# A change to a kernel

A Trainium2 kernel in Tile for eight cores. Each change is traced through the code before it is run; then its result is given, and at the end why.

## The inputs

From the reference program:

~~~python
D_MODEL = 1024
BATCH = 1
SEQ = 256
DEPTH = 1
HEAD_DIM = 64
N_HEADS_NA = 8
N_HEADS_DIL = 8
D_NA = N_HEADS_NA * HEAD_DIM
D_DIL = N_HEADS_DIL * HEAD_DIM
D_MIX = D_NA + D_DIL
GRID_W = 64
NA_ROWS_MAX = 8
NA_COLS = 16
DIL_CONFIGS = ((128, 1), (512, 4), (2048, 16))
Q_BLOCK = 128
PEER_HEADS = 8
PEER_NKEYS = 128
PEER_N = PEER_NKEYS * PEER_NKEYS
PEER_DKEY = 256
PEER_TOPK = 16
PEER_TOKEN_BLOCK = 128
EPS = 1e-6
kernel_name = "hybrid_na_dilated_peer_block"
_drawn_inputs = setup_float32
def setup_float32(seed: int = 0) -> dict:
    key = jax.random.key(0)
    ks = jax.random.split(key, 16)
    f32 = jnp.float32
    L, D = DEPTH, D_MODEL
    def nrm(k, shape, std):
        return jax.random.normal(k, shape, f32) * std
    return {
        "x": nrm(ks[0], (BATCH, SEQ, D), 1.0),
        "c": nrm(ks[1], (BATCH, D), 1.0),
        "ada_w": nrm(ks[2], (L, D, 6 * D), 0.5 * D ** -0.5),
        "ada_b": nrm(ks[3], (L, 6 * D), 0.01),
        "norm1_g": 1.0 + nrm(ks[4], (L, D), 0.02),
        "w_in": nrm(ks[5], (L, D, 3 * D_MIX), D ** -0.5),
        "na_rpb": nrm(ks[6], (L, N_HEADS_NA, 2 * NA_ROWS_MAX - 1, 2 * NA_COLS - 1), 0.1),
        "out_norm_na_g": 1.0 + nrm(ks[7], (L, D_NA), 0.02),
        "out_norm_dil_g": 1.0 + nrm(ks[8], (L, D_DIL), 0.02),
        "w_out": nrm(ks[9], (L, D_MIX, D), D_MIX ** -0.5),
        "norm2_g": 1.0 + nrm(ks[10], (L, D), 0.02),
        "peer_wq": nrm(ks[11], (L, D, PEER_HEADS * PEER_DKEY), D ** -0.5),
        "peer_subkeys": nrm(ks[12], (L, 2, PEER_NKEYS, PEER_DKEY // 2), (PEER_DKEY // 2) ** -0.5),
        "peer_u": nrm(ks[13], (L, PEER_N, D), D ** -0.5),
        "peer_v": nrm(ks[14], (L, PEER_N, D), 1.0),
        "final_g": 1.0 + nrm(ks[15], (D,), 0.02),
    }
def setup_float32(seed=0):
    import zlib
    import numpy as np
    out = dict(_drawn_inputs(seed))
    spreads = {}
    factors = {'norm1_g': 4.169,
     'na_rpb': 2.865,
     'out_norm_na_g': 69.623,
     'out_norm_dil_g': 71.765,
     'final_g': 23.04,
     'norm2_g': 17.964}
    for name, (base, spread) in spreads.items():
        noise = np.random.default_rng([zlib.crc32(name.encode()), seed]).standard_normal(out[name].shape)
        drawn = base * np.exp(spread * noise) if base else spread * noise
        out[name] = __import__('jax').numpy.asarray(drawn.astype(out[name].dtype))
    for name, factor in factors.items():
        out[name] = (out[name] * factor).astype(out[name].dtype)
    return out
def setup_inputs():
    return {k: jnp.asarray(v).astype(jnp.bfloat16) for k, v in setup_float32(0).items()}
~~~

## The kernel

This version passes the check below. Parts that the changes do not touch are left out, as marked.

~~~python
from contextlib import ExitStack
import numpy as np
import ml_dtypes
import concourse.bass as bass
import concourse.tile as tile
from concourse import mybir
F32 = mybir.dt.float32
F16 = mybir.dt.float16
BF16 = mybir.dt.bfloat16
I32 = mybir.dt.int32
U16 = mybir.dt.uint16
AF = mybir.ActivationFunctionType
OP = mybir.AluOpType
AX = mybir.AxisListType
GROUPS = [list(range(8))]
NEG = -1.0e30
EPS = 1e-6
DIL_SCALE = 64.0
def input_shard_spec():
    eight = ("core_a", "core_b", "hbm")
    return {
        "c": (None, eight),
        "ada_w": (None, eight, None),
        "na_rpb": (None, eight, None, None),
        "peer_wq": (None, None, eight),
        "out_norm_na_g": (None, eight),
        "out_norm_dil_g": (None, eight),
    }
# ... lines 29 to 32 left out
    mult = (dist <= 64) * 1.0 + (dist % 4 == 0) + (dist % 16 == 0)
# ... lines 34 to 44 left out
def kernel(tc, ins, outs):
# ... lines 46 to 50 left out
    ET = mybir.EngineType
    def after(inst, dep, why="bulk load behind an exchange"):
        tc.add_manual_dep(inst.ins, dep.ins.name,
                          mybir.DependencyInfo(mybir.DependencyClass.Sync, mybir.DependencyReason.DATA), reason=why)
        return inst
    with ExitStack() as st:
        cst = st.enter_context(tc.sbuf_pool(name="cst", bufs=1))
        big = st.enter_context(tc.sbuf_pool(name="big", bufs=1))
        wk = st.enter_context(tc.sbuf_pool(name="wk", bufs=1))
# ... lines 60 to 62 left out
        psm = st.enter_context(tc.psum_pool(name="psm", bufs=2))
        psg = st.enter_context(tc.psum_pool(name="psg", bufs=2))
        st.enter_context(tc.manual_schedule(engines={ET.PE, ET.Activation, ET.DVE, ET.SP}))
        def exchange(dst, src, **pat):
            with tc.collective(replica_groups=GROUPS, shared_outs=[dst], sems=1) as cc:
                (recv,) = cc.sems
                inc = cc.remote_dma_broadcast_einops(dst, src, remote_sem=recv, **pat)
                cc.wait_inc(recv, inc, acquire=[dst])
        def exchanges(items):
            with tc.collective(replica_groups=GROUPS, shared_outs=[i[0] for i in items], sems=len(items)) as cc:
                incs = [cc.remote_dma_broadcast_einops(d, x, remote_sem=sem, **pat)
                        for (d, x, pat), sem in zip(items, cc.sems)]
                for (d, x, pat), sem, inc in zip(items, cc.sems, incs):
                    cc.wait_inc(sem, inc, acquire=[d])
        s.preload_act_table_set("natural_log_exp_and_others")
        ct = cst.tile([128, 1], BF16, name="ct")
        sy.dma_start(out=ct[:], in_=ins["c"].rearrange("o p -> p o"))
        subk = cst.tile([128, 2, 128], BF16, name="subk")
        xa = big.tile([128, 2, 1024], BF16, name="xa", tag="r1")
        sy.dma_start(out=xa[:, 0, :], in_=ins["x"][0][0:128, :])
        adaw = big.tile([128, 6144], BF16, name="adaw", tag="adaw")
# ... lines 84 to 86 left out
        vrow = cst.tile([56, 128], BF16, name="vrow")
        sy.dma_start(out=vrow[0:48, :], in_=ins["ada_b"].rearrange("o (k p) -> (o k) p", p=128))
        sy.dma_start(out=vrow[48:56, :], in_=ins["norm1_g"].rearrange("o (k p) -> (o k) p", p=128))
        win = big.tile([128, 8, 6, 64], BF16, name="win", tag="r3")
        wsrc = ins["w_in"].rearrange("o (k p) (c n) -> p (o k) c n", p=128, n=512)
        def load_win_b(a, b, k0, k1):
            return sy.dma_start(out=win[:, k0:k1, 2 * a + b, :], in_=wsrc[:, k0:k1, 3 * b + a, bass.ds(pid * 64, 64)])
        def load_win(a):
            for b in range(2):
                load_win_b(a, b, 0, 8)
        load_win_b(0, 0, 0, 8)
        load_win_b(0, 1, 0, 4)
        dif = cst.tile([128, 128], I32, name="dif")
        g.iota(dif[:], pattern=[[1, 128]], base=0, channel_multiplier=-1)
        sumi = cst.tile([128, 128], I32, name="sumi")
        g.iota(sumi[:], pattern=[[1, 128]], base=0, channel_multiplier=1)
        par = cst.tile([16, 128], I32, name="par")
        g.iota(par[:], pattern=[[0, 128]], base=0, channel_multiplier=1)
        zero = cst.tile([128, 256], BF16, name="zero")
        v.memset(zero[:], 0.0)
        def warm(n, pool=psg, tag="g"):
            wp = pool.tile([128, 256], F32, name="wp", tag=tag)
            for _ in range(n):
                pe.matmul(wp[:], lhsT=zero[:, 0:128], rhs=zero[:], start=True, stop=True)
        warm(6)
        identb = cst.tile([128, 128], BF16, name="identb")
        v.tensor_scalar(out=identb[:], in0=dif[:], scalar1=0, scalar2=None, op0=OP.is_equal)
        ident16 = cst.tile([128, 128], F16, name="ident16")
        v.tensor_copy(out=ident16[:], in_=identb[:])
        ones = cst.tile([128, 128], BF16, name="ones")
        v.memset(ones[:], 1.0 / 1024)
        epst = cst.tile([128, 1], F32, name="epst")
        v.memset(epst[:], EPS)
        ident64 = cst.tile([128, 128], F16, name="ident64")
        v.tensor_scalar(out=ident64[:], in0=ident16[:], scalar1=DIL_SCALE, scalar2=None, op0=OP.mult)
        vrowB = cst.tile([16, 128], BF16, name="vrowB")
        g.dma_start(out=vrowB[0:8, :], in_=ins["norm2_g"].rearrange("o (k p) -> (o k) p", p=128))
        g.dma_start(out=vrowB[8:16, :], in_=ins["final_g"].rearrange("(k p) -> k p", p=128))
        og = cst.tile([128, 1], BF16, name="og")
        g.dma_start(out=og[0:64, :], in_=ins["out_norm_na_g"].rearrange("o p -> p o"))
        g.dma_start(out=og[64:128, :], in_=ins["out_norm_dil_g"].rearrange("o p -> p o"))
        iota7 = cst.tile([128, 128], I32, name="iota7")
        g.iota(iota7[:], pattern=[[1, 128]], base=0, channel_multiplier=0)
        code = cst.tile([128, 78], I32, name="code")
# ... lines 131 to 133 left out
        iotaA = cst.tile([128, 16, 16], F16, name="iotaA")
        g.iota(iotaA[:], pattern=[[1, 16], [0, 16]], base=0, channel_multiplier=0,
               allow_small_or_imprecise_dtypes=True)
        sg = cst.tile([128, 1], F32, name="sg")
# ... lines 138 to 141 left out
        sc16 = cst.tile([128, 1], F16, name="sc16")
        v.tensor_tensor(out=sc16[:], in0=sg[:], in1=ct[:], op=OP.mult)
        def rpow(dst, ss):
            t = rot.tile(list(ss.shape), F32, name="lnt")
            s.activation(out=t[:], in_=ss, func=AF.Ln, bias=epst[0:ss.shape[0], :])
            s.activation(out=dst, in_=t[:], func=AF.Exp, scale=-0.5)
        def over_t(ap, n=8):
            return ap.unsqueeze(2).broadcast_to([128, n, 32])
        def over_k(ap, n=8):
            return ap.unsqueeze(1).broadcast_to([128, n, 32])
        warm(6, pst, "t")
        ssx = cst.tile([128, 2, 2], F32, name="ssx")
        ss1 = cst.tile([128, 2], F32, name="ss1")
        r0 = cst.tile([128, 2], F32, name="r0")
        diag = wk.tile([128, 2, 128], F16, name="diag")
        def modulate(lo, n, act=False):
            ps = psm.tile([128, n], F32, name="mps", tag="m")
            for f in range(n):
                fc = 128 * (lo + f)
                last = pe.matmul(ps[:, f:f + 1], lhsT=adaw[:, fc:fc + 128], rhs=sc16[:], start=True, stop=True)
            mine = wk.tile([128, n], F32, name="mymod%d" % lo)
            s.activation(out=mine[:], in_=ps[:], func=AF.Copy) if act else v.tensor_copy(out=mine[:], in_=ps[:])
            got = last
            parts = wk.tile([128, 8, n], F32, name="mod8_%d" % lo)
            return got, parts, (parts[:], mine[:], dict(repeat="R p f -> S p R f"))
        def modulate_pe(ps, lo, f0, f1):
            for f in range(f0, f1):
                fc = 128 * (lo + f)
                pe.matmul(ps[:, f:f + 1], lhsT=adaw[:, fc:fc + 128], rhs=sc16[:], start=True, stop=True)
        def mod_sum(dst, parts, lo, n):
            v.tensor_reduce(out=dst, in_=parts[:].rearrange("p r f -> p f r"), axis=AX.X, op=OP.add)
            return v.tensor_tensor(out=dst, in0=dst, in1=vec[:, lo:lo + n], op=OP.add)
        junk = big.tile([128, 2, 1024], BF16, name="junk", tag="wout")
        def squares(b):
            s.activation(out=junk[:, b, 0:512], in_=xa[:, b, 0:512], func=AF.Square, accum_out=ssx[:, b, 0:1])
            v.scalar_tensor_tensor(out=junk[:, b, 512:1024], in0=xa[:, b, 512:1024], scalar=1.0, in1=xa[:, b, 512:1024],
                                   op0=OP.mult, op1=OP.mult, accum_out=ssx[:, b, 1:2])
            v.tensor_tensor(out=ss1[:, b:b + 1], in0=ssx[:, b, 0:1], in1=ssx[:, b, 1:2], op=OP.add)
            s.activation(out=ss1[:, b:b + 1], in_=ss1[:, b:b + 1], func=AF.Ln, bias=epst[:], scale=1.0 / 1024)
            s.activation(out=r0[:, b:b + 1], in_=ss1[:, b:b + 1], func=AF.Exp, scale=-0.5)
        def diagonal(b):
            v.tensor_scalar(out=diag[:, b, :], in0=identb[:], scalar1=r0[:, b:b + 1], scalar2=None, op0=OP.mult)
        CK = range(8)
        xTp = [(psm if j % 2 == 0 else psg).tile([128, 2, 256], F32, name="xTp%d" % j, tag="s" if j % 2 == 0 else "g")
               for j in range(4)]
        def normed(b):
            for k in CK:
                pe.matmul(xTp[k // 2][:, k % 2, 128 * b:128 * b + 128], lhsT=xa[:, b, 128 * k:128 * k + 128],
                          rhs=diag[:, b, :], start=True, stop=True)
        squares(0)
        sel = cst.tile([16, 2, 128], BF16, name="sel")
        v.tensor_scalar(out=par[:], in0=par[:], scalar1=1, scalar2=None, op0=OP.bitwise_and)
        one8 = cst.tile([8, 128], BF16, name="one8")
        v.memset(one8[:], 1.0)
        for h in range(2):
            v.tensor_scalar(out=sel[:, h, :], in0=par[:], scalar1=h, scalar2=None, op0=OP.is_equal)
        v.tensor_scalar(out=sumi[:], in0=sumi[:], scalar1=127, scalar2=None, op0=OP.bitwise_and)
        flip = cst.tile([128, 128], BF16, name="flip")
        v.tensor_scalar(out=flip[:], in0=sumi[:], scalar1=63, scalar2=None, op0=OP.is_equal)
        blk = cst.tile([128, 2], BF16, name="blk")
        v.memset(blk[:, 0:2], 0.0)
        v.memset(blk[0:64, 0:1], 1.0 / 512)
        v.memset(blk[64:128, 1:2], 1.0 / 512)
        warm(7, psm, "m")
        diagonal(0)
        got_my, parts1, m_exchange = modulate(0, 16)
# ... lines 208 to 210 left out
        vec = cst.tile([128, 72], F32, name="vec")
        vps = pst.tile([128, 56], BF16, name="vps", tag="t")
        pe.transpose(vps[:], vrow[:], identb[0:56, 0:56])
        warm(5, psm, "m")
        modA = cst.tile([128, 16], F32, name="modA")
        v.tensor_copy(out=vec[:, 0:56], in_=vps[:])
        mod_sum(modA[:], parts1, 0, 16)
        diagonal(1)
        A1 = cst.tile([128, 8], F32, name="A1")
        v.scalar_tensor_tensor(out=A1[:], in0=modA[:, 8:16], scalar=1.0, in1=vec[:, 48:56], op0=OP.add, op1=OP.mult)
        normed(1)
        rpb = cst.tile([64, 7, 64], BF16, name="rpb")
# ... lines 223 to 226 left out
        bias = big.tile([128, 584], U16, name="bias", tag="bias")
# ... lines 228 to 233 left out
        wcol = cst.tile([128, 8, 128], BF16, name="wcol")
# ... lines 235 to 238 left out
        hT = big.tile([128, 8, 256], F16, name="hT", tag="r2")
        for k in CK:
            i = xTp[k // 2][:, k % 2, :]
            if (k // 2) % 2 == 0:
                hT_inst = v.tensor_scalar(out=hT[:, k, :], in0=i, scalar1=A1[:, k:k + 1], scalar2=modA[:, k:k + 1],
                                          op0=OP.mult, op1=OP.add)
            else:
                s.activation(out=hT[:, k, :], in_=i, func=AF.Identity, scale=A1[:, k:k + 1], bias=modA[:, k:k + 1])
        iotaT = cst.tile([128, 128, 16], F16, name="iotaT")
        iota_inst = g.iota(iotaT[:], pattern=[[1, 128], [0, 16]], base=0, channel_multiplier=0,
               allow_small_or_imprecise_dtypes=True)
        tc.add_manual_dep(iota_inst.ins, hT_inst.ins.name,
                          mybir.DependencyInfo(mybir.DependencyClass.NoSync, mybir.DependencyReason.DATA),
                          reason="not ahead of the exchanges")
        sps = [[(psm if h == 0 else psg).tile([128, 256], F32, name="sp%d%d" % (h, b), tag="s" if h == 0 else "g")
                for b in range(2)] for h in range(2)]
        pps = [psm.tile([128, 256], F32, name="pp%d" % j, tag="m") for j in range(2)]
        qk = [wk.tile([128, 256], F16, name="qk%d" % j) for j in range(2)]
        vv = wk.tile([128, 2, 128], F16, name="vv")
        oT = wk.tile([128, 256], F16, name="oT")
        def project(j, ks):
            for k in ks:
                pe.matmul(pps[j][:], lhsT=win[:, k, 2 * j:2 * j + 2, :].rearrange("p a b -> p (a b)"), rhs=hT[:, k, :],
                          start=(k == 0), stop=(k == 7))
        v_evac = [pst.tile([128, 128], F32, name="ppv", tag="t") for _ in range(2)]
        def project_v(b):
            for k in range(8):
                pe.matmul(v_evac[b][:], lhsT=hT[:, k, 128 * b:128 * b + 128],
                          rhs=win[:, k, 4:6, :].rearrange("p a b -> p (a b)"), start=(k == 0), stop=(k == 7))
        rpbm = cst.tile([64, 7, 64], BF16, name="rpbm")
        v.tensor_tensor(out=rpbm[:], in0=rpb[:], in1=namask[0:64, :].unsqueeze(1).broadcast_to([64, 7, 64]), op=OP.add)
        project(0, (0, 2, 1, 3, 4, 6))
        project(1, (0, 2, 1, 3))
        project(0, (5, 7))
        s.activation(out=qk[0][:], in_=pps[0][:], func=AF.Copy, scale=0.125)
        project(1, (4, 6, 5, 7))
        v.tensor_copy(out=qk[1][:], in_=pps[1][:])
        for b in range(2):
            pe.matmul(sps[1][b][:], lhsT=ident64[:], rhs=dilb[:, b, :], start=True, stop=False)
        for b in range(2):
            for half in range(2):
                lo = 3 - 2 * b - half
                pe.matmul(sps[0][b][64 * half:64 * half + 64, :], lhsT=flip[0:64, 0:64],
                          rhs=rpbm[:, lo:lo + 4, :].rearrange("p a b -> p (a b)"), start=True, stop=False)
        for h in (1, 0):
            for b in range(2):
                pe.matmul(sps[h][b][:], lhsT=qk[0][64 * h:64 * h + 64, 128 * b:128 * b + 128],
                          rhs=qk[1][64 * h:64 * h + 64, :], start=False, stop=True)
        for b in range(2):
            project_v(b)
        ps_, sms = {}, {}
        for h in (1, 0):
            for b in range(2):
                mx = wk.tile([128, 1], F32, name="mx%d%d" % (h, b))
                v.tensor_reduce(out=mx[:], in_=sps[h][b][:], axis=AX.X, op=OP.max, negate=True)
                p = wk.tile([128, 256], F16, name="p%d%d" % (h, b))
                sm = wk.tile([128, 1], F32, name="sm%d%d" % (h, b))
                s.activation(out=p[:], in_=sps[h][b][:], func=AF.Exp, bias=mx[:], accum_out=sm[:])
                ps_[h, b], sms[h, b] = p, sm
        def recip(h, b):
            v.reciprocal(out=sms[h, b][:], in_=sms[h, b][:])
        def scale_p(h, b):
            p = ps_[h, b]
            v.tensor_scalar(out=p[:], in0=p[:], scalar1=sms[h, b][:], scalar2=None, op0=OP.mult)
        ogf = cst.tile([128, 1], F32, name="ogf")
        recip(1, 0)
# ... lines 305 to 312 left out
        for b in range(2):
            s.activation(out=vv[:, b, :], in_=v_evac[b][:], func=AF.Copy)
        ptp1 = psm.tile([128, 2, 2, 128], F16, name="ptp1", tag="m")
        ptp0 = [(psm, psg)[b].tile([128, 2, 128], F16, name="ptp0%d" % b, tag="mg"[b]) for b in range(2)]
        mod2 = psg.tile([128, 24], F32, name="mps", tag="g")
# ... lines 318 to 321 left out
        pTs = [wk.tile([128, 2, 2, 128], F16, name="pT%d" % h) for h in range(2)]
        s.activation(out=pTs[1][:], in_=ptp1[:], func=AF.Copy)
        for b in range(2):
            v.tensor_copy(out=pTs[0][:, b], in_=ptp0[b][:])
        mine_b = wk.tile([128, 24], F32, name="mymod16")
        s.activation(out=mine_b[:], in_=mod2[:], func=AF.Copy)
        parts2 = wk.tile([128, 8, 24], F32, name="mod8_16")
        m2_exchange = (parts2[:], mine_b[:], dict(repeat="R p f -> S p R f"))
        ops = psm.tile([128, 256], F32, name="ops", tag="s")
        for kb in range(2):
            pe.matmul(ops[64:128, :], lhsT=vv[:, kb, 64:128], rhs=pTs[1][:, :, kb, :], start=(kb == 0), stop=(kb == 1))
        for b in range(2):
            for kb in range(2):
                pe.matmul(ops[0:64, 128 * b:128 * b + 128], lhsT=vv[:, kb, 0:64], rhs=pTs[0][:, b, kb, :],
                          start=(kb == 0), stop=(kb == 1))
        v.tensor_scalar(out=oT[:], in0=ops[:], scalar1=ogf[:], scalar2=None, op0=OP.mult)
        vx = pst.tile([128, 272], BF16, name="vx", tag="t")
        pe.transpose(vx[:, 0:16], vrowB[:], identb[0:16, 0:16])
        for b in range(2):
            pe.transpose(vx[:, 16 + 128 * b:144 + 128 * b], xa[:, b, bass.ds(pid * 128, 128)], identb[:])
        sqo = wk.tile([128, 256], BF16, name="sqo")
        s.activation(out=sqo[:], in_=ops[:], func=AF.Square)
        s.activation(out=vec[:, 56:72], in_=vx[:, 0:16], func=AF.Copy)
        xcT = wk.tile([128, 256], BF16, name="xcT")
        s.activation(out=xcT[:], in_=vx[:, 16:272], func=AF.Copy)
        warm(2, pst, "t")
        ssp = psm.tile([2, 256], F32, name="ssp", tag="m")
        got_o = pe.matmul(ssp[:], lhsT=blk[:], rhs=sqo[:], start=True, stop=True)
        ssb = wk.tile([2, 256], BF16, name="ssb")
        v.tensor_copy(out=ssb[:], in_=ssp[:])
        oall = big.tile([128, 8, 256], F16, name="oall", tag="r0")
        ss16 = wk.tile([16, 256], BF16, name="ss16")
        exchanges([m2_exchange, (oall[:], oT[:], dict(repeat="R p f -> S p R f")),
                   (ss16[:], ssb[:], dict(repeat="R p f -> S (R p) f"))])
        skT = cst.tile([128, 2, 128], BF16, name="skT")
        skp = psm.tile([128, 2, 128], BF16, name="skp", tag="s")
        for j in range(2):
            pe.transpose(skp[:, j, :], subk[:, j, :], identb[:])
        v.tensor_copy(out=skT[:].rearrange("p q (m j) -> p j q m", j=2), in_=skp[:].rearrange("p j (q m) -> p j q m", q=2))
        Uq = [upl.tile([128, 4, 1024], BF16, name="uq") for _ in range(4)]
        us = ins["peer_u"].rearrange("o (a b) d -> a (o b) d", a=128)
        vs = ins["peer_v"].rearrange("o (a b) d -> a (o b) d", a=128)
        bulk = []
        def load_rows(dst, src, il, dep=None):
            d = sy.dma_start(out=dst[:, il % 4, :], in_=src[:, bass.ds(pid * 16 + il, 1), :])
            if dep is not None:
                after(d, dep)
            if len(bulk) >= 3:
                after(d, bulk[-3], "paced bulk load")
            bulk.append(d)
        wq = big.tile([128, 8, 256], BF16, name="wq", tag="wq")
# ... lines 373 to 376 left out
        UT = big.tile([128, 16, 8, 128], BF16, name="UT")
        gl = big.tile([128, 16, 256], F16, name="gl")
        done_t = [0]
        Vq = []
        def load_v(i):
            t = upl.tile([128, 4, 1024], BF16, name="uq")
            for il in range(4 * i, 4 * i + 4):
                load_rows(t, vs, il)
            Vq.append(t)
        wide = [True]
        uts = []
        def u_transposes_pe(il):
            done_t[0] = il + 1
            for hf in range(2):
                pool, tag = (psg, "g") if wide[0] and il % 2 else (pst, "t")
                ut = pool.tile([128, 4, 128], BF16, name="ut", tag=tag)
                for c in range(4):
                    cc_ = 4 * hf + c
                    pe.transpose(ut[:, c, :], Uq[il // 4][:, il % 4, 128 * cc_:128 * cc_ + 128], identb[:])
                uts.append((il, hf, ut))
        def u_evac(ev):
            for e in ev:
                il, hf, ut = uts.pop(0)
                if e == "v":
                    v.tensor_copy(out=UT[:, il, 4 * hf:4 * hf + 4, :], in_=ut[:])
                else:
                    s.activation(out=UT[:, il, 4 * hf:4 * hf + 4, :], in_=ut[:], func=AF.Copy)
                if hf and il % 4 == 3 and il // 4 < 3:
                    late_v.append(il // 4 + 1)
        def u_transposes(ev, upto):
            while done_t[0] < upto:
                u_transposes_pe(done_t[0])
                u_evac(ev)
        late_v = []
        u_transposes("ss", 1)
        modB = cst.tile([128, 24], F32, name="modB")
        mod_sum(modB[:], parts2, 16, 24)
        G1, SH2, SC2 = modB[:, 0:8], modB[:, 8:16], modB[:, 16:24]
        mine2 = wk.tile([128, 2, 8], F32, name="mine2")
        A2 = mine2[:, 1, :]
        v.scalar_tensor_tensor(out=A2, in0=SC2, scalar=1.0, in1=vec[:, 56:64], op0=OP.add, op1=OP.mult)
        v.tensor_copy(out=mine2[:, 0, :], in_=G1)
        v.tensor_tensor(out=mine2[:], in0=mine2[:], in1=myhot.unsqueeze(1).broadcast_to([128, 2, 8]), op=OP.mult)
        own2 = cst.tile([128, 2], F32, name="own2")
        v.tensor_reduce(out=own2[:], in_=mine2[:], axis=AX.X, op=OP.add)
        h2n = wk.tile([128, 8, 264], F16, name="h2n")
        v.tensor_copy(out=h2n[:, :, 256], in_=SH2)
        u_transposes("vv", 2)
        dG = wk.tile([128, 128], F16, name="dG")
        v.tensor_scalar(out=dG[:], in0=ident16[:], scalar1=own2[:, 0:1], scalar2=None, op0=OP.mult)
        yps = [psm.tile([128, 256], F32, name="yps%d" % h, tag="s") for h in range(2)]
        rps = psm.tile([128, 2, 256], F32, name="rps", tag="m")
        for h in range(2):
            pe.matmul(rps[:, h, :], lhsT=sel[:, h, :], rhs=ss16[:], start=True, stop=True)
        x2p = psm.tile([128, 256], F32, name="x2p", tag="m")
        for k in range(8):
            for h in range(2):
                sl = slice(64 * h, 64 * h + 64)
                pe.matmul(yps[h][:], lhsT=wcol[sl, k, :], rhs=oall[sl, k, :], start=(k == 0), stop=(k == 7))
        r1 = wk.tile([128, 2, 256], F32, name="r1", tag="w2a")
        lnr = wk.tile([128, 2, 256], F32, name="lnr", tag="w2c")
        s.activation(out=lnr[:], in_=rps[:], func=AF.Ln, bias=epst[:])
        s.activation(out=r1[:], in_=lnr[:], func=AF.Exp, scale=-0.5)
        x2 = wk.tile([128, 256], F32, name="x2")
        tw = [wk.tile([128, 256], F16, name="tw%d" % h) for h in range(2)]
        for h in range(2):
            v.tensor_tensor(out=tw[h][:], in0=yps[h][:], in1=r1[:, h, :], op=OP.mult)
        pe.matmul(x2p[:], lhsT=identb[:], rhs=xcT[:], start=True, stop=False)
        u_transposes_pe(2)
        for h in range(2):
            pe.matmul(x2p[:], lhsT=dG[:], rhs=tw[h][:], start=False, stop=(h == 1))
        h2o = wk.tile([128, 256], F16, name="h2o")
        sq2 = wk.tile([128, 256], BF16, name="sq2")
        s.activation(out=h2o[:], in_=x2p[:], func=AF.Copy, scale=own2[:, 1:2])
        s.activation(out=sq2[:], in_=x2p[:], func=AF.Square)
        u_transposes_pe(3)
        ss2p = psm.tile([1, 256], F32, name="ss2p", tag="m")
        pe.matmul(ss2p[:], lhsT=ones[:, 0:1], rhs=sq2[:], start=True, stop=True)
        qbp = psm.tile([128, 2], F32, name="qbp", tag="s")
        for q in range(2):
            for c in range(8):
                pe.matmul(qbp[:, q:q + 1], lhsT=wq[:, c, 128 * q:128 * q + 128], rhs=h2n[:, c, 256:257],
                          start=(c == 0), stop=(c == 7))
        v.tensor_copy(out=x2[:], in_=x2p[:])
        ss2b = wk.tile([1, 256], BF16, name="ss2b")
        got_h = v.tensor_copy(out=ss2b[:], in_=ss2p[:])
        u_evac("ss")
        u_evac("vv")
        qb = cst.tile([128, 2], F32, name="qb")
        v.tensor_copy(out=qb[:], in_=qbp[:])
        h2T = big.tile([128, 8, 256], F16, name="h2T", tag="r1")
        warm(3, psm, "s")
        u_transposes_pe(4)
        ss8 = wk.tile([8, 256], BF16, name="ss8")
        xnew = wk.tile([128, 8, 32], F32, name="xnew")
        exchanges([(h2T[:], h2o[:], dict(repeat="R p f -> S p R f")),
                   (ss8[:], ss2b[:], dict(repeat="R p f -> S (R p) f")),
                   (xnew[:], x2[:], dict(rearrange="R p (S t) -> S p R t"))])
        for il in range(5, 16):
            load_rows(Uq[il // 4], us, il, got_h if il == 5 else None)
        sy.dma_start(out=adaw[:, 5120:6144], in_=adsrc[:, 5120:6144])
        def a_block(il):
            ap_ = psm.tile([128, 257], F32, name="ap", tag="m")
            for c in range(8):
                pe.matmul(ap_[:], lhsT=UT[:, il, c, :], rhs=h2n[:, c, 0:257], start=(c == 0), stop=(c == 7))
            ub = rot.tile([128, 1], F32, name="ub")
            s.activation(out=ub[:], in_=ap_[:, 256:257], func=AF.Copy)
            s.activation(out=gl[:, il, :], in_=ap_[:, 0:256], func=AF.Gelu, bias=ub[:])
        load_v(0)
        u_evac("sv")
        r2 = wk.tile([128, 256], F16, name="r2")
        r2p = psm.tile([128, 256], F32, name="r2p", tag="m")
        pe.matmul(r2p[:], lhsT=one8[:], rhs=ss8[:], start=True, stop=True)
        rpow(r2[:], r2p[:])
        s.preload_act_table_set("gelu_and_others")
        qT = wk.tile([128, 2, 256], F16, name="qT")
        qf = wk.tile([128, 2, 256], F32, name="qf", tag="w2b")
        def normalise(eng, c0, c1):
            eng.tensor_tensor(out=h2n[:, c0:c1, 0:256], in0=h2T[:, c0:c1, :],
                              in1=r2[:].unsqueeze(1).broadcast_to([128, c1 - c0, 256]), op=OP.mult)
        normalise(g, 5, 8)
        for q in range(2):
            normalise(v, q, q + 1)
            pp = psm.tile([128, 256], F32, name="pq", tag="s")
            for c in range(8):
                pe.matmul(pp[:], lhsT=wq[:, c, 128 * q:128 * q + 128], rhs=h2T[:, c, :], start=(c == 0), stop=(c == 7))
            o = qT[:, q, :].rearrange("p (h r t) -> p r h t", h=2, r=8)
            v.tensor_tensor(out=qf[:, q, :], in0=pp[:], in1=r2[:], op=OP.mult)
            v.tensor_scalar(out=o, in0=qf[:, q, :].rearrange("p (r h t) -> p r h t", h=2, t=16), scalar1=qb[:, q:q + 1],
                            scalar2=None, op0=OP.add)
        normalise(v, 2, 5)
        u_transposes("ss", 7)
        scp = psm.tile([128, 2, 2, 128], F32, name="scp", tag="s")
        for q in range(2):
            for b in range(2):
                pe.matmul(scp[:, q, b, :], lhsT=qT[:, q, 128 * b:128 * b + 128], rhs=skT[:, q, :], start=True, stop=True)
        u_transposes("ss", 8)
        ge = wk.tile([128, 2, 16], F32, name="ge")
        def route():
            scs = wk.tile([128, 4, 128], I32, name="scs", tag="w2c")
            v.scalar_tensor_tensor(out=scs[:], in0=scp[:].rearrange("p q b n -> p (q b) n").bitcast(I32), scalar=-128,
                                   in1=iota7[:].unsqueeze(1).broadcast_to([128, 4, 128]),
                                   op0=OP.bitwise_and, op1=OP.bitwise_or)
            top = wk.tile([128, 2, 2, 16], F32, name="top")
            topf = top[:].rearrange("p q b a -> p (q b) a")
            x0 = scs[:].bitcast(F32)
            x1 = wk.tile([128, 4, 128], F32, name="x1", tag="w2a")
            for i in range(4):
                v.max(out=topf[:, i, 0:8], in_=x0[:, i, :])
            for i in range(4):
                v.match_replace(out=x1[:, i, :], in_to_replace=topf[:, i, 0:8], in_values=x0[:, i, :], imm_value=-3.0e38)
            for i in range(4):
                v.max(out=topf[:, i, 8:16], in_=x1[:, i, :])
            tix = wk.tile([128, 4, 16], I32, name="tix")
            v.tensor_scalar(out=tix[:], in0=topf.bitcast(I32), scalar1=127, scalar2=None, op0=OP.bitwise_and)
            tixb = wk.tile([128, 4, 16, 16], F16, name="tixb", tag="w2d")
            g.tensor_copy(out=tixb[:], in_=tix[:].unsqueeze(3).broadcast_to([128, 4, 16, 16]))
            cand = wk.tile([128, 2, 78], F32, name="cand")
            for (o, a0, na, nb) in ((0, 0, 2, 16), (32, 2, 2, 5), (42, 4, 12, 3)):
                v.tensor_tensor(out=cand[:, :, o:o + na * nb].rearrange("p b (x y) -> p b x y", y=nb),
                                in0=top[:, 0, :, a0:a0 + na].unsqueeze(3).broadcast_to([128, 2, na, nb]),
                                in1=top[:, 1, :, 0:nb].unsqueeze(2).broadcast_to([128, 2, na, nb]), op=OP.add)
            ci = cand[:].bitcast(I32)
            v.scalar_tensor_tensor(out=ci, in0=ci, scalar=-256, in1=code[:].unsqueeze(1).broadcast_to([128, 2, 78]),
                                   op0=OP.bitwise_and, op1=OP.bitwise_or)
            best = wk.tile([128, 2, 16], F32, name="best")
            c1 = wk.tile([128, 2, 78], F32, name="c1")
            for b in range(2):
                v.max(out=best[:, b, 0:8], in_=cand[:, b])
            for b in range(2):
                v.match_replace(out=c1[:, b], in_to_replace=best[:, b, 0:8], in_values=cand[:, b], imm_value=-3.0e38)
            for b in range(2):
                v.max(out=best[:, b, 8:16], in_=c1[:, b])
            v.tensor_tensor(out=ge[:], in0=best[:], in1=best[:, :, 0:1].broadcast_to([128, 2, 16]), op=OP.subtract)
            pa = wk.tile([128, 2, 2, 16], I32, name="pa")
            bi = best[:].bitcast(I32)
            v.tensor_scalar(out=pa[:, 0], in0=bi, scalar1=4, scalar2=15, op0=OP.logical_shift_right,
                            op1=OP.bitwise_and)
            v.tensor_scalar(out=pa[:, 1], in0=bi, scalar1=15, scalar2=None, op0=OP.bitwise_and)
            paf = wk.tile([128, 4, 16], F16, name="paf")
            v.tensor_copy(out=paf[:], in_=pa[:].rearrange("p q b j -> p (q b) j"))
            gd = wk.tile([128, 2, 16], F32, name="gd")
            return paf, gd, tixb
        def route2(paf, gd, tixb):
            v.tensor_scalar(out=gd[:], in0=ge[:], scalar1=-1.0, scalar2=1.0, op0=OP.mult, op1=OP.add)
            eq = wk.tile([128, 4, 16, 16], F16, name="eq", tag="w2b")
            v.tensor_tensor(out=eq[:], in0=paf[:].unsqueeze(2).broadcast_to([128, 4, 16, 16]),
                            in1=iotaA[:].unsqueeze(1).broadcast_to([128, 4, 16, 16]), op=OP.is_equal)
            v.reciprocal(out=gd[:], in_=gd[:])
            v.tensor_tensor(out=eq[:], in0=eq[:], in1=tixb[:], op=OP.mult)
            v.scalar_tensor_tensor(out=ge[:], in0=ge[:], scalar=1.0, in1=gd[:], op0=OP.add, op1=OP.mult)
            v.tensor_tensor(out=eq[:, :, 0:8], in0=eq[:, :, 0:8], in1=eq[:, :, 8:16], op=OP.add)
            gz = wk.tile([128, 2], F32, name="gz")
            v.tensor_reduce(out=gz[:], in_=ge[:], axis=AX.X, op=OP.add)
            v.tensor_tensor(out=eq[:, :, 0:4], in0=eq[:, :, 0:4], in1=eq[:, :, 4:8], op=OP.add)
            v.reciprocal(out=gz[:], in_=gz[:])
            v.tensor_tensor(out=eq[:, :, 0:2], in0=eq[:, :, 0:2], in1=eq[:, :, 2:4], op=OP.add)
            pk = wk.tile([128, 2, 3, 16], F16, name="pk")
            v.tensor_tensor(out=pk[:, :, 2, :], in0=ge[:], in1=gz[:].unsqueeze(2).broadcast_to([128, 2, 16]), op=OP.mult)
            v.tensor_tensor(out=pk[:, :, 0:2, :].rearrange("p b q j -> p q b j"),
                            in0=eq[:, :, 0].rearrange("p (q b) j -> p q b j", b=2),
                            in1=eq[:, :, 1].rearrange("p (q b) j -> p q b j", b=2), op=OP.add)
            return pk
        def send_route(pk):
            pkp = psg.tile([48, 256], F16, name="pkp", tag="g")
            for b in range(2):
                pe.transpose(pkp[:, 128 * b:128 * b + 128], pk[:, b].rearrange("p a b -> p (a b)"), ident16[:])
            pks = wk.tile([48, 8, 2, 16], F16, name="pks")
            v.tensor_copy(out=pks[:], in_=pkp[:].rearrange("p (b s t) -> p s b t", b=2, s=8))
            rt = wk.tile([128, 3, 32], F16, name="rt")
            exchange(rt[:], pks[:].rearrange("p s b t -> p (s b t)"),
                     rearrange="R (k j) (S t) -> S (R j) k t", sizes=dict(k=3))
            return rt
        ohs = big.tile([128, 2, 2, 128, 16], F16, name="ohs", tag="wout")
        eh = wk.tile([128, 8, 32], F16, name="eh")
        el = wk.tile([128, 16, 32], F16, name="el")
        lo = wk.tile([128, 32], F16, name="lo")
        hi = wk.tile([128, 32], F16, name="hi")
        def one_hots(b, rt):
            v.tensor_tensor(out=ohs[:, b, 0], in0=rt[:, 0, 16 * b:16 * b + 16].unsqueeze(1).broadcast_to([128, 128, 16]),
                            in1=iotaT[:], op=OP.is_equal)
            if b == 0:
                v.tensor_scalar(out=hi[:], in0=rt[:, 1, :], scalar1=16392.5, scalar2=None, op0=OP.add)
                v.scalar_tensor_tensor(out=lo[:], in0=rt[:, 1, :], scalar=16400.0, in1=hi[:], op0=OP.add, op1=OP.subtract)
            sl = slice(16 * b, 16 * b + 16)
            v.scalar_tensor_tensor(out=eh[:, :, sl], in0=iotaT[:, 0:128:16, :], scalar=16400.0,
                                   in1=hi[:, sl].unsqueeze(1).broadcast_to([128, 8, 16]), op0=OP.add, op1=OP.is_equal)
            v.tensor_tensor(out=el[:, :, sl], in0=lo[:, sl].unsqueeze(1).broadcast_to([128, 16, 16]),
                            in1=iotaA[:], op=OP.is_equal)
            v.tensor_tensor(out=eh[:, :, sl], in0=eh[:, :, sl],
                            in1=rt[:, 2, sl].unsqueeze(1).broadcast_to([128, 8, 16]), op=OP.mult)
            v.tensor_tensor(out=ohs[:, b, 1].rearrange("p (h l) t -> p h l t", l=16),
                            in0=eh[:, :, sl].unsqueeze(2).broadcast_to([128, 8, 16, 16]),
                            in1=el[:, :, sl].unsqueeze(1).broadcast_to([128, 8, 16, 16]), op=OP.mult)
        gss = [big.tile([128, 128, 16], F16, name="gs%d" % b, tag="r%d" % b) for b in range(2)]
        def gate_matrix(b, tqs, ev):
            gs = gss[b]
            for tq in tqs:
                gp = psg.tile([128, 4, 128], F32, name="gp", tag="g")
                for tl in range(4):
                    t = 4 * tq + tl
                    pe.matmul(gp[:, tl, :], lhsT=ohs[:, b, 0, :, t], rhs=ohs[:, b, 1, :, t], start=True, stop=True)
                o, i = gs[:, :, 4 * tq:4 * tq + 4], gp[:].rearrange("p t x -> p x t")
                if ev[tq] == "v":
                    v.tensor_copy(out=o, in_=i)
                else:
                    s.activation(out=o, in_=i, func=AF.Copy)
            if 3 not in tqs:
                return None
            gr = big.tile([128, 8, 16, 16], F16, name="gr%d" % b, tag="r%d" % (2 + b))
            exchanges([m3_exchange][b:] + [(gr[:].rearrange("p r i t -> p r (i t)"), gs[:].rearrange("p x t -> p (x t)"),
                                            dict(rearrange="R p (S f) -> S p R f"))])
            return gr
        W = big.tile([128, 16, 256], F16, name="W")
        Wv = W[:].rearrange("p i (r h t) -> p i r h t", h=2, t=16)
        glv = gl[:].rearrange("p i (r h t) -> p i r h t", h=2, t=16)
        def weigh(iq, b, gr):
            sl = slice(4 * iq, 4 * iq + 4)
            v.tensor_tensor(out=Wv[:, sl, :, b, :], in0=gr[:, :, sl, :].rearrange("p r i t -> p i r t"),
                            in1=glv[:, sl, :, b, :], op=OP.mult)
        def flush_v():
            while late_v:
                load_v(late_v.pop(0))
        flush_v()
        parts_r = route()
        for il in range(5):
            a_block(il)
            if il in (0, 2):
                u_transposes("ss", 9 + il // 2)
        flush_v()
        s.activation(out=ge[:], in_=ge[:], func=AF.Tanh, scale=0.5)
        pk = route2(*parts_r)
        a_block(5)
        u_transposes("ss", 11)
        a_block(6)
        u_transposes("ss", 12)
        flush_v()
        a_block(7)
        rts = send_route(pk)
        one_hots(0, rts)
        one_hots(1, rts)
        u_transposes("ss", 13)
        a_block(8)
        wide[0] = False
        u_transposes("ss", 14)
        a_block(9)
        _, parts3, m3_exchange = modulate(40, 8, True)
        u_transposes("ss", 15)
        a_block(10)
        u_transposes("ss", 16)
        a_block(11)
        gate_matrix(0, (0, 1), "ssss")
# ... lines 669 to 672 left out
        G2 = cst.tile([128, 8], F32, name="G2")
# ... lines 674 to 680 left out
        s.preload_act_table_set("natural_log_exp_and_others")
        xnv = xnew[:].rearrange("p c (h t) -> p h c t", h=2)
        class Half:
            def __init__(self, hf, pool, tag):
                self.hf = hf
                self.sqs = {}
                self.xf = wk.tile([128, 8, 16], F32, name="xf%d" % hf)
                self.xg = wk.tile([128, 8, 16], BF16, name="xg%d" % hf)
                self.cs = psg.tile([16, 1], F32, name="cs4_%d" % hf, tag="g")
                self.where = (pool, tag)
                self.fp = None
            def multiply(self, c0, c1):
                n = c1 - c0
                ypart = wk.tile([128, 8, n, 16], BF16, name="ypart%d_%d" % (self.hf, c0))
                for c in range(c0, c1):
                    yp = psm.tile([128, 128], F32, name="yp", tag="ms"[c // 2 % 2])
                    for il in range(16):
                        pe.matmul(yp[:], lhsT=Vq[il // 4][:, il % 4, 128 * c:128 * c + 128], rhs=Wv[:, il, :, self.hf, :],
                                  start=(il == 0), stop=(il == 15))
                    src = yp[:].rearrange("p (s t) -> p s t", t=16)
                    if c % 2 == 1:
                        s.activation(out=ypart[:, :, c - c0, :], in_=src, func=AF.Copy, scale=G2[:, c:c + 1])
                    else:
                        v.tensor_scalar(out=ypart[:, :, c - c0, :], in0=src, scalar1=G2[:, c:c + 1], scalar2=None,
                                        op0=OP.mult)
                yall = wk.tile([128, 8, 16 * n], BF16, name="yall%d_%d" % (self.hf, c0))
                exchange(yall[:], ypart[:].rearrange("p s c t -> p (s c t)"), rearrange="R p (S f) -> S p R f")
                return yall
            def finish(self, c0, c1, yall, on_pe):
                n, sl, xf = c1 - c0, slice(c0, c1), self.xf
                if on_pe:
                    ysum = psm.tile([128, 16 * n], F32, name="ysum", tag="m")
                    lo = 0
                    for ya in yall:
                        w = ya.shape[2]
                        for r in range(8):
                            pe.matmul(ysum[:, lo:lo + w], lhsT=identb[:], rhs=ya[:, r, :], start=(r == 0), stop=(r == 7))
                        lo += w
                else:
                    ysum = wk.tile([128, 16 * n], F32, name="ysum%d_%d" % (self.hf, c0))
                    v.tensor_reduce(out=ysum[:], in_=yall[:].rearrange("p r f -> p f r"), axis=AX.X, op=OP.add)
                v.tensor_tensor(out=xf[:, sl], in0=ysum[:].rearrange("p (c t) -> p c t", t=16),
                                in1=xnv[:, self.hf, sl], op=OP.add)
                sq = wk.tile([128, n, 16], BF16, name="sqf%d_%d" % (self.hf, c0))
                s.activation(out=sq[:], in_=xf[:, sl], func=AF.Square)
                self.sqs[c0] = sq
                gf = vec[:, 64 + c0:64 + c1].unsqueeze(2).broadcast_to([128, n, 16])
                v.tensor_tensor(out=self.xg[:, sl], in0=xf[:, sl], in1=gf, op=OP.mult)
            def sums(self, c0, c1):
                for c in range(c0, c1):
                    pe.matmul(self.cs[:], lhsT=self.sqs[c0][:, c - c0, :], rhs=ones[:, 0:1], start=(c == 0), stop=(c == 7))
            def flips(self, c0, c1):
                if self.fp is None:
                    pool, tag = self.where
                    self.fp = [pool.tile([16, 128 * n], BF16, name="fp%d%d" % (self.hf, n), tag=tag) for n in (5, 3)]
                for c in range(c0, c1):
                    pe.transpose(self.fp[c // 5][:, 128 * (c % 5):128 * (c % 5) + 128], self.xg[:, c, :], identb[:])
            def norm(self):
                self.r3 = wk.tile([16, 1], F32, name="r3_%d" % self.hf)
                rpow(self.r3[:], self.cs[:])
            def store(self, wide):
                r3 = self.r3
                fo = wk.tile([16, 1024], BF16, name="fo%d" % self.hf, tag=("w2c", "w2d")[self.hf])
                a, b = (0, 1) if wide == "s" else (1, 0)
                cut = (slice(0, 640), slice(640, 1024))
                s.activation(out=fo[:, cut[a]], in_=self.fp[a][:], func=AF.Copy, scale=r3[:])
                v.tensor_scalar(out=fo[:, cut[b]], in0=self.fp[b][:], scalar1=r3[:], scalar2=None, op0=OP.mult)
                fall = big.tile([16, 8, 1024], BF16, name="fall%d" % self.hf, tag=("adaw", "wout")[self.hf])
                return fall, (fall[:], fo[:], dict(repeat="R p f -> S p R f"))
        h0 = Half(0, pst, "t")
        ya = h0.multiply(0, 4)
        for iq in range(4):
            weigh(iq, 1, gr1)
        yb = h0.multiply(4, 8)
        h1 = Half(1, psm, "s")
        yc = h1.multiply(0, 3)
        h0.finish(0, 4, ya, False)
        yd = h1.multiply(3, 6)
        h0.finish(4, 8, yb, False)
        yf = h1.multiply(6, 8)
        h0.sums(0, 4)
# ... lines 762 to 765 left out
        fall0, f0_exchange = h0.store("s")
        h1.finish(0, 6, [yc, yd], True)
        h1.finish(6, 8, [yf], True)
        h1.sums(0, 6)
        h1.sums(6, 8)
# ... lines 771 to 774 left out
        exchanges([f0_exchange, f1_exchange])
        for hf, fall in enumerate((fall0, fall1)):
            sy.dma_start(out=out[0].rearrange("(r h p) d -> h p r d", r=8, h=2)[hf], in_=fall[:])
~~~

## The check

Each version is built for the chip and then run in the instruction-level simulator with its race detector on. The run must end, and the outputs must be finite and agree with the reference within bounds. A version can fail by a data race, a semaphore race, a deadlock, NaN or inf, wrong values, a read of memory that it has not written, or a refusal by the build. The simulator fills memory that was never written with NaN and refuses most reads of bytes that still belong to an earlier tile. Tile gives a tile its slot at its first write; tiles of one tag take their slots in the order in which the code first writes them, while other ready work may be reordered; a deadlock over slots is found when the kernel is built.

## Change 1, to the kernel above

~~~diff
--- before.py
+++ after.py
@@ -460,13 +460,21 @@
         v.tensor_copy(out=x2[:], in_=x2p[:])
         ss2b = wk.tile([1, 256], BF16, name="ss2b")
         got_h = v.tensor_copy(out=ss2b[:], in_=ss2p[:])
-        u_evac("ss")
+        qb = cst.tile([128, 2], BF16, name="qb")
+        v.tensor_copy(out=qb[:], in_=qbp[:])
+        qsp = psm.tile([1, 2, 128], F32, name="qsp", tag="s")
+        for q in range(2):
+            pe.matmul(qsp[:, q, :], lhsT=qb[:, q:q + 1], rhs=skT[:, q, :], start=True, stop=True)
+        qs = wk.tile([1, 2, 128], F16, name="qs")
+        u_evac("s")
+        s.activation(out=qs[:], in_=qsp[:], func=AF.Copy)
+        u_evac("s")
         u_evac("vv")
-        qb = cst.tile([128, 2], F32, name="qb")
-        v.tensor_copy(out=qb[:], in_=qbp[:])
         h2T = big.tile([128, 8, 256], F16, name="h2T", tag="r1")
         warm(3, psm, "s")
         u_transposes_pe(4)
+        scp = psm.tile([128, 2, 2, 128], F32, name="scp", tag="s")
+        pe.matmul(scp[:], lhsT=one8[0:1, :], rhs=qs[:].unsqueeze(2).broadcast_to([1, 2, 2, 128]), start=True, stop=False)
         ss8 = wk.tile([8, 256], BF16, name="ss8")
         xnew = wk.tile([128, 8, 32], F32, name="xnew")
         exchanges([(h2T[:], h2o[:], dict(repeat="R p f -> S p R f")),
@@ -490,26 +498,23 @@
         rpow(r2[:], r2p[:])
         s.preload_act_table_set("gelu_and_others")
         qT = wk.tile([128, 2, 256], F16, name="qT")
-        qf = wk.tile([128, 2, 256], F32, name="qf", tag="w2b")
         def normalise(eng, c0, c1):
             eng.tensor_tensor(out=h2n[:, c0:c1, 0:256], in0=h2T[:, c0:c1, :],
                               in1=r2[:].unsqueeze(1).broadcast_to([128, c1 - c0, 256]), op=OP.mult)
         normalise(g, 5, 8)
         for q in range(2):
             normalise(v, q, q + 1)
-            pp = psm.tile([128, 256], F32, name="pq", tag="s")
+            pp = (psm, psg)[q].tile([128, 256], F32, name="pq", tag="sg"[q])
             for c in range(8):
                 pe.matmul(pp[:], lhsT=wq[:, c, 128 * q:128 * q + 128], rhs=h2T[:, c, :], start=(c == 0), stop=(c == 7))
             o = qT[:, q, :].rearrange("p (h r t) -> p r h t", h=2, r=8)
-            v.tensor_tensor(out=qf[:, q, :], in0=pp[:], in1=r2[:], op=OP.mult)
-            v.tensor_scalar(out=o, in0=qf[:, q, :].rearrange("p (r h t) -> p r h t", h=2, t=16), scalar1=qb[:, q:q + 1],
-                            scalar2=None, op0=OP.add)
+            v.tensor_tensor(out=o, in0=pp[:].rearrange("p (r h t) -> p r h t", h=2, t=16),
+                            in1=r2[:].rearrange("p (r h t) -> p r h t", h=2, t=16), op=OP.mult)
         normalise(v, 2, 5)
         u_transposes("ss", 7)
-        scp = psm.tile([128, 2, 2, 128], F32, name="scp", tag="s")
         for q in range(2):
             for b in range(2):
-                pe.matmul(scp[:, q, b, :], lhsT=qT[:, q, 128 * b:128 * b + 128], rhs=skT[:, q, :], start=True, stop=True)
+                pe.matmul(scp[:, q, b, :], lhsT=qT[:, q, 128 * b:128 * b + 128], rhs=skT[:, q, :], start=False, stop=(q == 1 and b == 1))
         u_transposes("ss", 8)
         ge = wk.tile([128, 2, 16], F32, name="ge")
         def route():
@@ -627,6 +632,8 @@
             exchanges([m3_exchange][b:] + [(gr[:].rearrange("p r i t -> p r (i t)"), gs[:].rearrange("p x t -> p (x t)"),
                                             dict(rearrange="R p (S f) -> S p R f"))])
             return gr
+        identf = wk.tile([128, 128], F32, name="identf")
+        v.tensor_copy(out=identf[:], in_=identb[:])
         W = big.tile([128, 16, 256], F16, name="W")
         Wv = W[:].rearrange("p i (r h t) -> p i r h t", h=2, t=16)
         glv = gl[:].rearrange("p i (r h t) -> p i r h t", h=2, t=16)
@@ -710,22 +717,25 @@
                 n, sl, xf = c1 - c0, slice(c0, c1), self.xf
                 if on_pe:
                     ysum = psm.tile([128, 16 * n], F32, name="ysum", tag="m")
+                    pe.matmul(ysum[:], lhsT=identf[:], rhs=xnv[:, self.hf, sl], start=True, stop=False)
                     lo = 0
                     for ya in yall:
                         w = ya.shape[2]
                         for r in range(8):
-                            pe.matmul(ysum[:, lo:lo + w], lhsT=identb[:], rhs=ya[:, r, :], start=(r == 0), stop=(r == 7))
+                            pe.matmul(ysum[:, lo:lo + w], lhsT=identb[:], rhs=ya[:, r, :], start=False, stop=(r == 7 and ya is yall[-1]))
                         lo += w
                 else:
                     ysum = wk.tile([128, 16 * n], F32, name="ysum%d_%d" % (self.hf, c0))
                     v.tensor_reduce(out=ysum[:], in_=yall[:].rearrange("p r f -> p f r"), axis=AX.X, op=OP.add)
-                v.tensor_tensor(out=xf[:, sl], in0=ysum[:].rearrange("p (c t) -> p c t", t=16),
-                                in1=xnv[:, self.hf, sl], op=OP.add)
+                x3 = ysum[:].rearrange("p (c t) -> p c t", t=16)
+                if not on_pe:
+                    v.tensor_tensor(out=xf[:, sl], in0=x3, in1=xnv[:, self.hf, sl], op=OP.add)
+                    x3 = xf[:, sl]
                 sq = wk.tile([128, n, 16], BF16, name="sqf%d_%d" % (self.hf, c0))
-                s.activation(out=sq[:], in_=xf[:, sl], func=AF.Square)
+                s.activation(out=sq[:], in_=x3, func=AF.Square)
                 self.sqs[c0] = sq
                 gf = vec[:, 64 + c0:64 + c1].unsqueeze(2).broadcast_to([128, n, 16])
-                v.tensor_tensor(out=self.xg[:, sl], in0=xf[:, sl], in1=gf, op=OP.mult)
+                v.tensor_tensor(out=self.xg[:, sl], in0=x3, in1=gf, op=OP.mult)
             def sums(self, c0, c1):
                 for c in range(c0, c1):
                     pe.matmul(self.cs[:], lhsT=self.sqs[c0][:, c - c0, :], rhs=ones[:, 0:1], start=(c == 0), stop=(c == 7))
~~~

### Trace

1. The diff, hunk by hunk.
 - Hunk 1: `qb` becomes BF16 and is written earlier. New `qsp` is PSUM [1,2,128] F32, psm tag "s". New `qs` is wk [1,2,128] F16. `u_evac("ss")` is split around the `qs` copy. `scp` moves ahead of the three exchanges and receives a K=1 matmul with `start=True`.
 - Hunk 2: `qf` (tag "w2b") goes. The second `pq` moves to psg tag "g". One multiply writes `qT` without the bias. The `scp` matmuls become `start=False`.
 - Hunk 3: new `identf`, wk [128,128] F32.
 - Hunk 4: the on-PE `finish` seeds `ysum` with `identf` times `xnv`, accumulates with `start=False`, and Square and the gain multiply read `ysum` directly.

2. Is the algebra of the bias kept? Before: score = sum over p of (pp·r2 + qb)[p]·skT[p,q,n]. After: (pp·r2)·skT plus `qsp[0,q,n]` = sum over p of qb[p,q]·skT[p,q,n]. `skT` has the same column order in both terms, so n names the same key. The seed `qs[:].unsqueeze(2).broadcast_to([1,2,2,128])` maps (q,b,n) to qs[q,n]. `scp[:, q, b, :]` has the same dimension order. With `one8[0:1,:]` as [1,128] of 1.0, every token gets the bias. The algebra holds.

3. Are the new operands initialised and legal? `one8` is memset over all 8 partitions. `skT` is written by `v.tensor_copy` well above. `qbp` reads `h2n[:, c, 256:257]`, written from SH2. `qsp` is written by two matmuls over columns 0–127 and 128–255, so `qs` reads written bytes only. The seed has K=1, M=128, N=2·2·128=512, 2048 B of F32, exactly one bank. BF16 stationary with F16 moving already occurs in `lhsT=adaw[...]`, `rhs=sc16[:]`. The two `qsp` matmuls both start in one bank. Clearing removes bits, not data, and neither accumulates later, so both halves survive.

4. Do the written-bits give addition in `scp`? The seed, with start, clears the bank, then sets bits on all 512 columns in all four quadrants. The four later matmuls write 128 columns each without start: q=0,b=0 on 0–127, q=0,b=1 on 128–255, up to q=1,b=1 on 384–511. Each adds to a set bit. No other start can hit this bank while `scp` is live, since two live tiles do not share a bank. As for `stop` being set only on the last one: the Trainium skill ("PSUM") says that last_mm has no observable effect on hardware. Each column gets seed plus one product.

5. Does rounding move the top-16 choice? Norm2_g is near 18, so queries are about 18 in scale, and F16 rounding of them in the passing code is about 0.008. The shift has scale around 0.3, so `qb` is about 0.3. Its BF16 rounding is about 0.0006 and the F16 rounding of `qs` is smaller. Both sit far under the existing rounding. The seed and the products add in fp32.

6. Slots of psm tag "s" (two): yps0, yps1, qbp, qsp, wp, scp, pq0, then later yp. `qbp` takes one when `tw[0]` has read yps0. `qsp` takes the other after `tw[1]`. `wp` needs qbp read by `v.tensor_copy(out=qb...)`. `scp` needs qsp read by the `qs` activation. `pq` 0 takes the slot that `scp` leaves, wp's or qsp's: wp has no reader, and qsp has been read by then. The old second `pq` would have needed pq0's slot again; it is now in "g". Nothing else printed of tag "s" is written until yp, after `route` has read `scp`.

7. Could these waits close a cycle? PE order: qbp, qsp (waits DVE `qb`), warm, transposes of il=4, seed (waits ACT `qs`). DVE order: x2, ss2b, qb, then "vv". It waits only for x2p, ss2p and qbp, all earlier on PE. ACT order: evacuate (2,0), `qs`, evacuate (2,1). The first and third wait for il=2 transposes, `qs` for qsp, all ahead on PE. The il=4 transposes take pst slots freed by ACT's two evacuations, and those need nothing later on PE. Every edge points backwards in program order.

8. Psg tag "g": il=3 fills both slots, and "vv" empties them before `pq` 1. `pq` 1 takes one slot; its reader is the DVE multiply, issued before `u_transposes("ss", 7)`. There il=5 takes g slots, one of them after that multiply. The multiply waits on the PE matmuls of pq1 and on `r2`, both earlier. No deadlock arises here.

9. The `qT` multiply: `o` is [128,8,2,16]; `pp` and `r2` viewed as "(r h t) -> p r h t" are [128,8,2,16]. One input is in PSUM, one in SBUF, which is allowed for VectorE. All 256 columns per q are written. Removing `qf` leaves "w2b" with `eq`, 2048 B, the same size as `qf`.

10. `identf`: 512 B, filled by DVE from `identb`, long before the first `finish`. With `qs` at 512 B the growth is about 1 KiB. The total cannot be formed, since `upl`'s buffer count is left out. The printed tiles do not point to a full memory.

11. The `ysum` seed for h1.finish(0,6): `identf` is F32 and `xnv[:, 1, 0:6]` is F32 [128,6,16], 96 columns against `ysum[:]` [128,96]. A 2-D output with a 3-D moving operand already occurs in `ops[64:128, :]`. Index 16c+t matches the later "(c t)" view. The seed sets bits on columns 0–95. yc adds to 0–47 and yd to 48–95, r=0..7 each. Its stop falls only on yd. For finish(6,8): 32 columns, yf of width 32. The value is the residual plus eight parts, as before. Is F32 on the PE admitted? The page on the language says that matmul loads fp32 weights itself, and both operands are F32. Products with 1.0 and 0.0 keep the fp32 residual.

12. Who supplies `xnew` to the PE? The exchange declares `acquire=[d]` for it, and `xnv` is a view of the same tile, so PE's read depends on that acquisition. `ya is yall[-1]` works on the list of tiles, and [yf] is handled too.

13. ACT Square and DVE multiply now both read `ysum` in one PSUM bank. The Trainium skill ("PSUM — Partial Sum Buffer") says that even two reads by different engines on one bank and quadrant collide. Does something order them? Both access one tile, and Tile serialises same-bank accesses by two engines within a tensor. `x2p`, read by ACT and by DVE, has the same shape. The edge runs from Square to the multiply, and Square waits only on PE, so no cycle follows.

14. `x3` when off PE: it is reassigned to `xf[:, sl]` after the add, so both readers see the sum. On PE `xf` is never written, and nothing printed reads it there. `sums` uses `sqs` and `flips` uses `xg`. Lines 762–765 and 771–774 are left out and are not guessed at.

15. Weighing. No fault was traced. The riskiest new access is the pair of ACT and DVE reads of `ysum`, closed by Tile's same-bank ordering within a tensor. Next is the F32 seed inside a BF16 group with partial-range continuation, closed by the bits that `pe.matmul(ysum[:], lhsT=identf[:], ...start=True...)` sets on every column. Some risk stays with space and with a builder rule on mixed groups. The forecast is that the version passes.

Verdict before the run: it passes the check (chance of passing: 83 in 100).

### Result

The version passed the check.

## Why change 1 passed

A near version deadlocked:

~~~text
concourse.bass_interp.DeadlockException: Deadlock detected!
Tile x1_777 (needed by I-782, InstMatchReplace from kernel.py::533) is waiting for a slot of tag 'w2a' of pool 'wk' (bufs=1); all of that tag's slots are held by identf_761.
Tile ap_967 (needed by I-968, InstMatmult from kernel.py::481) is waiting for a slot of tag 'm' of pool 'psm' (bufs=2); all of that tag's slots are held by ap_914, ap_938.
If the tiles on a line above must be live at the same time, raise bufs= for their tag or give some of them another tag.
Core 0, ins I-783, InstMatchReplace from kernel.py::533 deadlocked waiting for instruction I-782, InstMatchReplace from kernel.py::533 to start in instruction I-783
[cut]
~~~

From that version to this one (the hunks that bear on the fault; 2 others are left out):

~~~diff
--- before.py
+++ after.py
@@ -461,11 +461,19 @@
         ss2b = wk.tile([1, 256], BF16, name="ss2b")
         got_h = v.tensor_copy(out=ss2b[:], in_=ss2p[:])
-        u_evac("ss")
-        u_evac("vv")
         qb = cst.tile([128, 2], BF16, name="qb")
         v.tensor_copy(out=qb[:], in_=qbp[:])
+        qsp = psm.tile([1, 2, 128], F32, name="qsp", tag="s")
+        for q in range(2):
+            pe.matmul(qsp[:, q, :], lhsT=qb[:, q:q + 1], rhs=skT[:, q, :], start=True, stop=True)
+        qs = wk.tile([1, 2, 128], F16, name="qs")
+        u_evac("s")
+        s.activation(out=qs[:], in_=qsp[:], func=AF.Copy)
+        u_evac("s")
+        u_evac("vv")
         h2T = big.tile([128, 8, 256], F16, name="h2T", tag="r1")
         warm(3, psm, "s")
         u_transposes_pe(4)
+        scp = psm.tile([128, 2, 2, 128], F32, name="scp", tag="s")
+        pe.matmul(scp[:], lhsT=one8[0:1, :], rhs=qs[:].unsqueeze(2).broadcast_to([1, 2, 2, 128]), start=True, stop=False)
         ss8 = wk.tile([8, 256], BF16, name="ss8")
         xnew = wk.tile([128, 8, 32], F32, name="xnew")
@@ -502,5 +505,5 @@
         for q in range(2):
             normalise(v, q, q + 1)
-            pp = psm.tile([128, 256], F32, name="pq", tag="s")
+            pp = (psm, psg)[q].tile([128, 256], F32, name="pq", tag="sg"[q])
             for c in range(8):
                 pe.matmul(pp[:], lhsT=wq[:, c, 128 * q:128 * q + 128], rhs=h2T[:, c, :], start=(c == 0), stop=(c == 7))
@@ -510,11 +513,7 @@
         normalise(v, 2, 5)
         u_transposes("ss", 7)
-        scp = psm.tile([128, 2, 2, 128], F32, name="scp", tag="s")
         for q in range(2):
             for b in range(2):
-                pe.matmul(scp[:, q, b, :], lhsT=one8[0:1, :], rhs=qs[:, q, :], start=True, stop=False)
-        for q in range(2):
-            for b in range(2):
-                pe.matmul(scp[:, q, b, :], lhsT=qT[:, q, 128 * b:128 * b + 128], rhs=skT[:, q, :], start=False, stop=True)
+                pe.matmul(scp[:, q, b, :], lhsT=qT[:, q, 128 * b:128 * b + 128], rhs=skT[:, q, :], start=False, stop=(q == 1 and b == 1))
         u_transposes("ss", 8)
         ge = wk.tile([128, 2, 16], F32, name="ge")
@@ -634,5 +633,5 @@
                                             dict(rearrange="R p (S f) -> S p R f"))])
             return gr
-        identf = wk.tile([128, 128], F32, name="identf", tag="w2a")
+        identf = wk.tile([128, 128], F32, name="identf")
         v.tensor_copy(out=identf[:], in_=identb[:])
         W = big.tile([128, 16, 256], F16, name="W")
~~~

The easiest place to break was the life of `identf`. `v.tensor_copy(out=identf[:], in_=identb[:])` stands ahead of `parts_r = route()`. Its last readers are the seed matmuls in `finish` for `h1`, far later in the code, on PE. A slot of pool `wk` (bufs=1) given to it therefore stays taken right through `route()`.

The near version gave it `tag="w2a"`, the tag of `x1` in `route()`. The message names the pair: `x1_777`, needed by the InstMatchReplace I-782, waits for a `w2a` slot held by `identf_761`. By the code, `identf` cannot be released before `h1.finish`, which needs the routing that `x1` feeds, so the cycle is closed. The line on `ap_967` is likely a consequence: in ACT's order the readers of the `ap` tiles from `a_block(5)` on stand behind the Tanh of `ge`, which `route()` writes.

Here `identf = wk.tile([128, 128], F32, name="identf")` takes its own name as tag. `w2a` then goes only from `r1`, read by the `tw` multiplies, to `x1`. The slot rule comes from the message and from Tile's default-tag rule.

The moved `scp` also holds: its seed with `start=True` sets the written-bits on all 512 columns, and the four later matmuls use `start=False`. A slot of tag "s" is free for it once `qsp` is read, and the second `pq` goes to "g".

The trace in hindsight. The forecast was right, but its central slot risk was not examined. Step 10 treated `identf` only by size (512 B) and time of writing. It never asked whether its slot could be held across `route()`, which is what the near version's deadlock turns on. Steps 4, 6 and 8 did settle the moved `scp`.

Step 7 is false in "It waits only for x2p, ss2p and qbp": the DVE order listed there ends with "vv", which also waits for the il=3 transposes. They too stand earlier on PE, so no cycle follows.

Steps 7 and 10 rested on buffer counts of `pst` and `upl` that are left out. Step 11 guessed that the fp32 products keep the residual. The pass settles that space suffices, that the builder takes the F32 seed in the BF16 group, and that the values stay within bounds. Chip behaviour is not run.

To carry over. When a change adds a long-lived constant to a bufs=1 pool, check its tag as well as its bytes: where the tag has only one slot, the constant's last reader must not depend on a later tile of the same tag.
